# A change to a kernel

A Trainium2 kernel in Tile for eight cores. Each change is traced through the code before it is run; then its result is given, and at the end why.

## The inputs

From the reference program:

~~~python
D_MODEL = 1024
BATCH = 1
SEQ = 1024
DEPTH = 1
RET_HEADS = 4
RET_DK = 256
RET_DV = 512
RET_CHUNK = 128
RET_QK_W = RET_HEADS * RET_DK
RET_V_W = RET_HEADS * RET_DV
ATT_GROUPS = ((128, 1), (512, 4), (2048, 16))
N_ATT_GROUPS = len(ATT_GROUPS)
ATT_HEADS_PER_GROUP = 4
ATT_HEAD_DIM = 128
ATT_GROUP_W = ATT_HEADS_PER_GROUP * ATT_HEAD_DIM
N_ATT_HEADS = N_ATT_GROUPS * ATT_HEADS_PER_GROUP
REL_BUCKETS = 32
REL_MAX_DIST = 2048
D_FF = 4 * D_MODEL
N_BRANCHES = 2
RMS_EPS = 1e-6
GN_EPS = 1e-5
ROPE_BASE = 10000.0
IN_SIZES = ([RET_QK_W, RET_QK_W, RET_V_W, RET_V_W]
            + [ATT_GROUP_W] * (3 * N_ATT_GROUPS)
            + [D_MODEL] * N_BRANCHES)
IN_COLS = sum(IN_SIZES)
IN_OFFSETS = [sum(IN_SIZES[:i + 1]) for i in range(len(IN_SIZES) - 1)]
kernel_name = "hybrid_retention_dilated_attn_block"
_drawn_inputs = setup_float32
def setup_float32(seed: int = 0) -> dict:
    key = jax.random.key(0)
    ks = jax.random.split(key, 18)
    nrm = jax.random.normal
    f32 = jnp.float32
    return {
        "x": nrm(ks[0], (BATCH, SEQ, D_MODEL), f32),
        "c": nrm(ks[1], (BATCH, D_MODEL), f32),
        "w_ada": nrm(ks[2], (DEPTH, D_MODEL, 6 * D_MODEL), f32) * D_MODEL ** -0.5,
        "b_ada": nrm(ks[3], (DEPTH, 6 * D_MODEL), f32) * 0.02,
        "norm1_g": 1.0 + 0.02 * nrm(ks[4], (DEPTH, D_MODEL), f32),
        "w_in": nrm(ks[5], (DEPTH, D_MODEL, IN_COLS), f32) * D_MODEL ** -0.5,
        "rel_bias": nrm(ks[6], (REL_BUCKETS, N_ATT_HEADS), f32) * 0.5,
        "ret_gn_g": 1.0 + 0.02 * nrm(ks[7], (DEPTH, RET_V_W), f32),
        "ret_gn_b": 0.02 * nrm(ks[8], (DEPTH, RET_V_W), f32),
        "w_ret_out": nrm(ks[9], (DEPTH, RET_V_W, D_MODEL), f32) * RET_V_W ** -0.5,
        "w_att_out": nrm(ks[10], (DEPTH, ATT_GROUP_W, D_MODEL), f32) * ATT_GROUP_W ** -0.5,
        "w_o": nrm(ks[11], (DEPTH, D_MODEL, D_MODEL), f32) * D_MODEL ** -0.5,
        "norm2_g": 1.0 + 0.02 * nrm(ks[12], (DEPTH, D_MODEL), f32),
        "w_ff1": nrm(ks[13], (DEPTH, D_MODEL, D_FF), f32) * D_MODEL ** -0.5,
        "w_ff2": nrm(ks[14], (DEPTH, D_FF, D_MODEL), f32) * D_FF ** -0.5,
        "norm_f_g": 1.0 + 0.02 * nrm(ks[15], (D_MODEL,), f32),
    }
def setup_float32(seed=0):
    import zlib
    import numpy as np
    out = dict(_drawn_inputs(seed))
    spreads = {}
    factors = {'norm1_g': 5.291,
     'ret_gn_g': 21.418,
     'ret_gn_b': 21.525,
     'norm2_g': 13.749,
     'norm_f_g': 21.063,
     'rel_bias': 14.762}
    for name, (base, spread) in spreads.items():
        noise = np.random.default_rng([zlib.crc32(name.encode()), seed]).standard_normal(out[name].shape)
        drawn = base * np.exp(spread * noise) if base else spread * noise
        out[name] = __import__('jax').numpy.asarray(drawn.astype(out[name].dtype))
    for name, factor in factors.items():
        out[name] = (out[name] * factor).astype(out[name].dtype)
    return out
def setup_inputs():
    return {k: jnp.asarray(v).astype(jnp.bfloat16) for k, v in setup_float32(0).items()}
~~~

## The kernel

This version passes the check below. Parts that the changes do not touch are left out, as marked.

~~~python
import contextlib
import math
import numpy as np
import ml_dtypes
from concourse import mybir, bass
from concourse.libnrt import PhysicalAddress, get_dma_mask_from_physical, logical_to_physical_core_id
BF = mybir.dt.bfloat16
F32 = mybir.dt.float32
AF = mybir.ActivationFunctionType
ALU = mybir.AluOpType
AX = mybir.AxisListType
G8 = [list(range(8))]
NEG = -1e30
POOL = mybir.EngineType.Pool
MANUAL = True
def input_shard_spec():
    return {
        "w_ff1": (None, None, "hbm"),
        "w_ff2": (None, "hbm", None),
    }
def _bucket(dist):
    d = np.maximum(dist, 1).astype(np.float32)
    large = 16 + (np.log(d / np.float32(16)) / np.float32(math.log(2048 / 16)) * np.float32(16)).astype(np.int32)
    large = np.minimum(large, 31)
    return np.where(dist < 16, dist, large)
R1N, R2N = 1152, 384
def _consts():
    bf = ml_dtypes.bfloat16
    oh = np.zeros((33, R1N + 2 * R2N), np.float32)
    def fill(col, bucket_dist, valid):
        if valid:
            oh[int(_bucket(np.array([bucket_dist]))[0]), col] = 1.0
        else:
            oh[32, col] = NEG
    for y in range(R1N):
        m = 639 - y
        fill(y, m, 0 <= m <= 128)
    for y in range(R2N):
        m = 255 - y
        fill(R1N + y, m * 4, 0 <= m <= 128)
        fill(R1N + R2N + y, (m // 4) * 16, m >= 0 and m % 4 == 0 and m // 4 <= 128)
    ident = np.eye(128, dtype=np.float32)
    J = ident[::-1]
    caus = (np.arange(128)[None, :] >= np.arange(128)[:, None]).astype(np.float32)
    cst = np.concatenate([ident, J, caus, np.ones((128, 128), np.float32)], axis=1)
    rot = np.zeros((8, 128, 4, 512), np.float32)
    flag = np.zeros((8, 128, 1), np.float32)
# ... lines 48 to 50 left out
    for r in range(8):
        p, h = r % 2, r // 2
        lg = np.log1p(-(2.0 ** (-5.0 - h)))
        ang = (np.float32(1) * (p * 512 + i).astype(np.float32))[None, :] * inv.astype(np.float32)[:, None]
        c, s = np.cos(ang.astype(np.float64)), np.sin(ang.astype(np.float64))
        qd, kd = np.exp(lg * (i - 256)), np.exp(lg * (256 - i)) / 16.0
        rot[r, :, 0], rot[r, :, 1] = c * qd, s * qd
        rot[r, :, 2], rot[r, :, 3] = c * kd, s * kd
        flag[r] = math.exp(lg * 512) if p else 0.0
        hm[r] = 0.0 if p else NEG
    return oh.astype(bf), cst.astype(bf), rot.astype(bf), np.concatenate([flag, hm], axis=2)
def _target(arm, tr):
    lg = int(arm.logical)
    ph = logical_to_physical_core_id(lg - lg % 8 + tr, arm.node_id_4, trn_type="TRN2")
    return PhysicalAddress.from_phys(ph), get_dma_mask_from_physical(arm.pa.phys, ph)
def _mask0(r):
    ph = [logical_to_physical_core_id(i, 0, trn_type="TRN2") for i in (r, 0)]
    return get_dma_mask_from_physical(*ph)
def kernel(tc, ins, outs):
    nc = tc.nc
    PE, DV, AC, GP, SY = nc.tensor, nc.vector, nc.scalar, nc.gpsimd, nc.sync
    pid = nc.partition_id()
    p_ = pid % 2
    h_ = pid // 2
    x = ins["x"][0]
    w_in = ins["w_in"][0].rearrange("(k p) c -> p k c", p=128)
    w_ada = ins["w_ada"][0].rearrange("(k p) c -> p k c", p=128)
    oh_d, cst_d, rot_d, fh_d = [nc.inline_tensor(a, name=n) for a, n in zip(_consts(), ["c_oh", "c_cst", "c_rot", "c_fh"])]
    rscr = nc.dram_tensor("rscr", (1, R1N + 2 * R2N), BF)
    with contextlib.ExitStack() as es:
        P = es.enter_context(tc.sbuf_pool(name="keep", bufs=1))
        pmm = es.enter_context(tc.psum_pool(name="pmm", bufs=5))
        ph1 = contextlib.ExitStack()
        psx_cm = contextlib.ExitStack()
        psx = psx_cm.enter_context(tc.psum_pool(name="psx", bufs=1))
        sb = ph1.enter_context(tc.sbuf_pool(name="ph1", bufs=1))
        if MANUAL:
            es.enter_context(tc.manual_schedule())
        def mm():
            return pmm.tile([128, 512], F32, name="mm", tag="mm")
        def tr(n=512):
            return pmm.tile([128, n], BF, name="tr", tag="mm")
        hist = []
        def load(out, in_, depth=4):
            i = SY.dma_start(out=out, in_=in_)
            i = getattr(i, "ins", i)
            if len(hist) >= depth:
                tc.add_manual_dep(i, hist[len(hist) - depth].name, mybir.DependencyInfo(mybir.DependencyClass.Sync, mybir.DependencyReason.DATA), reason="queue depth")
            hist.append(i)
        crow = sb.tile([1, 1024], BF, name="crow")
        AC.dma_start(out=crow[:], in_=ins["c"][:, :])
        xh = sb.tile([128, 4, 1024], BF, name="xh", tag="xh")
        wad1 = sb.tile([128, 8, 256], BF, name="wad1", tag="wad1")
        for i in range(2):
            SY.dma_start(out=xh[:, 2 * i:2 * i + 2, :], in_=x[bass.ds(p_ * 512 + i * 256, 256), :].rearrange("(b p) c -> p b c", p=128))
            if i == 0:
                SY.dma_start(out=wad1[:], in_=w_ada[:, :, bass.ds(pid * 256, 256)])
        cst = P.tile([128, 512], BF, name="cst")
        vrow = sb.tile([56, 128], BF, name="vrow")
        AC.dma_start(out=cst[:], in_=cst_d[:, :])
        AC.dma_start(out=vrow[0:48, :], in_=ins["b_ada"][0].rearrange("(k p) -> k p", p=128))
        AC.dma_start(out=vrow[48:56, :], in_=ins["norm1_g"][0].rearrange("(k p) -> k p", p=128))
        ident, J, caus, ones = cst[:, 0:128], cst[:, 128:256], cst[:, 256:384], cst[:, 384:512]
        vrow2 = sb.tile([24, 128], BF, name="vrow2")
        fh = P.tile([128, 2], F32, name="fh")
        flag, hm = fh[:, 0:1], fh[:, 1:2]
        oh = sb.tile([33, R1N + 2 * R2N], BF, name="oh", tag="oh")
        rb = sb.tile([33, 3], BF, name="rb")
        DV.memset(rb[:], 1.0)
        def small_loads(n):
            if n == 0:
                SY.dma_start(out=oh[:], in_=oh_d[:, :])
                SY.dma_start(out=rb[0:32, :].unsqueeze(2), in_=ins["rel_bias"].rearrange("b (g h) -> b g h", g=3)[:, :, bass.ds(h_, 1)])
                return
            SY.dma_start(out=fh[:], in_=fh_d[bass.ds(pid, 1)].rearrange("o p a -> (o p) a"))
            for r0, ap, n in ((0, ins["norm2_g"][0], 8), (8, ins["ret_gn_g"][0, bass.ds(h_ * 512, 512)], 4),
                              (12, ins["ret_gn_b"][0, bass.ds(h_ * 512, 512)], 4), (16, ins["norm_f_g"][:], 8)):
                SY.dma_start(out=vrow2[r0:r0 + n, :], in_=ap.rearrange("(k p) -> k p", p=128))
        mhalf = P.tile([128, 2], F32, name="mhalf")
        DV.memset(mhalf[:], -0.5)
        one1 = P.tile([1, 1], BF, name="one1")
        DV.memset(one1[:], 1.0)
        wt = P.tile([128, 512], BF, name="wt")
        DV.memset(wt[:], 0.25)
        warm = P.tile([128, 1], F32, name="warm")
        AC.activation(warm[:], mhalf[:, 0:1], AF.Tanh)
        watt = P.tile([128, 8, 9, 128], BF, name="watt", tag="RA")
        wret = P.tile([128, 8, 1536], BF, name="wret", tag="RB")
        ATT0 = 6144
        order = [(1, 1), (2, 1), (0, 1), (1, 2), (2, 2), (0, 2), (0, 0), (1, 0), (2, 0)]
        slot = {gp: n for n, gp in enumerate(order)}
        def load_att(gp):
            g, part = gp
            load(watt[:, :, slot[gp], :], w_in[:, :, bass.ds(h_ * 128 + (ATT0 + (3 * g + part) * 512), 128)])
        cps = mm()
        for k in range(8):
            PE.matmul(cps[:, k:k + 1], crow[:, k * 128:(k + 1) * 128], one1[:], start=True, stop=True)
        th = sb.tile([128, 8], F32, name="th")
        AC.activation(th[:], cps[:, 0:8], AF.Tanh, scale=0.5)
        sc = P.tile([128, 8], BF, name="sc")
        DV.scalar_tensor_tensor(sc[:], th[:], 1.0, cps[:, 0:8], ALU.add, ALU.mult)
        def keep_warm(n, cols=512):
            m = psx.tile([128, 1536], F32, name="S", tag="S")
            for _ in range(n):
                PE.matmul(m[:, 0:cols], wt[:, 0:128], wt[:, 0:cols], start=True, stop=True)
        keep_warm(10)
        vc = P.tile([128, 56], F32, name="vc")
        vc2 = P.tile([128, 24], F32, name="vc2")
        def modulation_mm(w, ntile, name):
            m = mm()
            for j in range(ntile):
                for k in range(8):
                    PE.matmul(m[:, j:j + 1], w[:, k, j * 128:(j + 1) * 128], sc[:, k:k + 1], start=(k == 0), stop=(k == 7))
            mine = P.tile([128, ntile], F32, name="modmine" + name)
            def out():
                i = DV.tensor_scalar(mine[:], m[:, 0:ntile], 0.5, None, ALU.mult)
                return getattr(i, "ins", i)
            return mine, out
        def modulation_gather(mine, dst, stream):
            with tc.collective(replica_groups=G8, shared_outs=[dst], sems=1, stream=stream) as cc:
                inc = cc.remote_dma_broadcast_einops(dst, mine[:], remote_sem=cc.sems[0], repeat="R p f -> S p R f")
                cc.wait_inc(cc.sems[0], inc, acquire=[dst])
        sqt = [P.tile([128, 1024], BF, name="sq%d" % i) for i in range(2)]
        ssx = sb.tile([128, 4], F32, name="ssx")
        rsx = sb.tile([128, 4], F32, name="rsx")
        def x_sq(i):
            AC.activation(sqt[0][:], xh[:, 2 * i, :], AF.Square, scale=1.0 / 32, accum_out=ssx[:, 2 * i:2 * i + 1])
            DV.scalar_tensor_tensor(sqt[1][:], xh[:, 2 * i + 1, :], 1.0 / 1024, xh[:, 2 * i + 1, :], ALU.mult, ALU.mult, accum_out=ssx[:, 2 * i + 1:2 * i + 2])
            GP.tensor_scalar(ssx[:, 2 * i:2 * i + 2], ssx[:, 2 * i:2 * i + 2], 1e-6, None, ALU.add)
            GP.tensor_tensor(rsx[:, 2 * i:2 * i + 2], ssx[:, 2 * i:2 * i + 2], mhalf[:, 0:2], ALU.pow)
        def x_scale(b, eng):
            if eng == "v":
                DV.tensor_scalar(xh[:, b, :], xh[:, b, :], rsx[:, b:b + 1], None, ALU.mult)
            else:
                AC.mul(xh[:, b, :], xh[:, b, :], rsx[:, b:b + 1])
        mod1 = P.tile([128, 8, 2], F32, name="mod1")
        with tc.collective(replica_groups=G8, shared_outs=[mod1[:]], sems=1, stream="m1") as cc:
            x_sq(0)
            mine, gate = modulation_mm(wad1, 2, "m1")
            hist += [gate()] * 4
            inc = cc.remote_dma_broadcast_einops(mod1[:], mine[:], remote_sem=cc.sems[0], repeat="R p f -> S p R f")
            x_scale(0, "v")
            x_scale(1, "v")
            x_sq(1)
            cc.wait_inc(cc.sems[0], inc, acquire=[mod1[:]])
        load_att(order[0])
        load_att(order[1])
        vps = tr(56)
        PE.transpose(vps[:], vrow[:], ident[0:56, 0:56])
        AC.copy(vc[:], vps[:])
        hT = sb.tile([128, 8, 512], BF, name="hT")
        m1b = P.tile([128, 16], F32, name="m1b")
        A1 = P.tile([128, 8], F32, name="A1")
        B1 = m1b
        def affine(eng, out, in_, a, b):
            if eng == "v":
                DV.tensor_scalar(out, in_, a, b, ALU.mult, ALU.add)
            else:
                AC.activation(out, in_, AF.Identity, scale=a, bias=b)
        korder = (0, 4, 1, 5, 2, 6, 3, 7)
        def x_T(i):
            ts = [tr(1024), tr(1024)]
            for b in range(2):
                for k in korder:
                    PE.transpose(ts[k // 4][:, (k % 4) * 256 + b * 128:(k % 4) * 256 + (b + 1) * 128], xh[:, 2 * i + b, k * 128:(k + 1) * 128], ident)
            return ts
        def x_affine(i, ts):
            for k in korder:
                affine("va"[k // 4], hT[:, k, i * 256:(i + 1) * 256], ts[k // 4][:, (k % 4) * 256:(k % 4 + 1) * 256], A1[:, k:k + 1], B1[:, k:k + 1])
        def k_half(g, i, m):
            for n, k in enumerate(korder):
                PE.matmul(m[:, i * 256:(i + 1) * 256], watt[:, k, slot[(g, 1)], :], hT[:, k, i * 256:(i + 1) * 256], start=(n == 0), stop=(n == 7))
        ts0 = x_T(0)
        keep_warm(4)
        DV.tensor_tensor(m1b[:], mod1[:].rearrange("p r f -> p (r f)"), vc[:, 0:16], ALU.add)
        DV.scalar_tensor_tensor(A1[:], m1b[:, 8:16], 1.0, vc[:, 48:56], ALU.add, ALU.mult)
        x_affine(0, ts0)
        mk = [mm()]
        k_half(1, 0, mk[0])
        x_scale(2, "v")
        x_scale(3, "v")
        ts1 = x_T(1)
        x_affine(1, ts1)
        mk.append(mm())
        k_half(2, 0, mk[1])
        for gp in order[2:5]:
            load_att(gp)
        small_loads(0)
        load_att(order[5])
        small_loads(1)
        for gp in order[6:9]:
            load_att(gp)
        xo = P.tile([128, 1024], BF, name="xo")
        for q in range(2):
            load(xo[64 * q:64 * q + 64, :], x[bass.ds(pid * 64 + 512 * q, 64), :])
        load(wret[:, :, 256:512], w_in[:, :, bass.ds(h_ * 256 + 1024, 256)])
        rot = sb.tile([128, 4, 512], BF, name="rot")
        load(rot[:], rot_d[bass.ds(pid, 1)].rearrange("o p a b -> (o p) a b"))
        rrow = sb.tile([1, R1N + 2 * R2N], BF, name="rrow", tag="rrow")
        def bias_rows():
            rps = psx.tile([128, 1536], F32, name="S", tag="S")
            for (c0, n) in ((0, 512), (512, 512), (1024, 128)):
                PE.matmul(rps[0:1, c0:c0 + n], rb[:, 0:1], oh[:, c0:c0 + n], start=True, stop=True)
            DV.tensor_copy(rrow[:, 0:1152], rps[0:1, 0:1152])
            for g in (1, 2):
                c0 = R1N + (g - 1) * R2N
                rps2 = mm()
                PE.matmul(rps2[0:1, 0:R2N], rb[:, g:g + 1], oh[:, c0:c0 + R2N], start=True, stop=True)
                AC.copy(rrow[:, c0:c0 + R2N], rps2[0:1, 0:R2N])
            SY.dma_start(out=rscr[:, :], in_=rrow[:])
        M1 = sb.tile([128, 4, 640], BF, name="M1")
        M23 = sb.tile([128, 2, 256], BF, name="M23")
        rs = rscr[:, :]
        def overlap(off, pstep, n):
            return bass.AP(tensor=rs.tensor, offset=off, ap=[[pstep, 128], [1, n]])
        def bias_tiles():
            for g in range(2):
                SY.dma_start(out=M23[:, g, :], in_=overlap(R1N + g * R2N, 1, 256))
            for r in range(4):
                SY.dma_start(out=M1[:, r, :], in_=overlap(3 - r, 4, 640))
            DV.tensor_scalar(M1[:, :, 0:128], M1[:, :, 0:128], hm, None, ALU.add)
            DV.tensor_scalar(M23[:, :, 0:128], M23[:, :, 0:128], hm, None, ALU.add)
        def proj_T(w, hh, n=512):
            m = mm()
            for k in range(8):
                PE.matmul(m[:, 0:n], w(k), hh[:, k, :], start=(k == 0), stop=(k == 7))
            return m
        evn = [0]
        def evac(out, in_, scale=None, eng=None):
            evn[0] += 1
            if eng is None:
                eng = "v" if evn[0] % 2 else "a"
            if eng == "v":
                if scale is None:
                    DV.tensor_copy(out, in_)
                else:
                    DV.tensor_scalar(out, in_, scale, None, ALU.mult)
            else:
                if scale is None:
                    AC.copy(out, in_)
                else:
                    AC.mul(out, in_, scale)
        kvsend = sb.tile([128, 2304], BF, name="kvsend")
        kvrecv = sb.tile([128, 2304], BF, name="kvrecv")
        k1own = sb.tile([128, 512], BF, name="k1own")
        v1own = sb.tile([128, 4, 128], BF, name="v1own")
        for j, (g, dst) in enumerate(((1, kvsend[:, 0:512]), (2, kvsend[:, 512:1024]), (0, k1own[:]))):
            if j < 2:
                k_half(g, 1, mk[j])
            else:
                mk.append(mm())
                for n, k in enumerate(korder):
                    PE.matmul(mk[2][:], watt[:, k, slot[(g, 1)], :], hT[:, k, :], start=(n == 0), stop=(n == 7))
            evac(dst, mk[j][:], eng="vav"[j])
        evac(kvsend[:, 2048:2176], k1own[:, 384:512])
        hTv = hT[:].rearrange("p k (l r) -> p k r l", r=4)
        for r in range(4):
            m = mm()
            for k in range(8):
                PE.matmul(m[:, 0:256], hTv[:, k, r, :], watt[:, k, 3:5, :].rearrange("p a b -> p (a b)"), start=(k == 0), stop=(k == 7))
            evac(kvsend[:, 1024 + r * 256:1024 + (r + 1) * 256], m[:, 0:256])
            if r == 1:
                bias_rows()
                t = tr(24)
                PE.transpose(t[:], vrow2[:], ident[0:24, 0:24])
                DV.tensor_copy(vc2[:], t[:])
        for b in (3, 0, 1, 2):
            m = mm()
            for k in range(8):
                PE.matmul(m[:, 0:128], hT[:, k, b * 128:(b + 1) * 128], watt[:, k, 5, :], start=(k == 0), stop=(k == 7))
            evac(v1own[:, b, :], m[:, 0:128])
            if b == 3:
                evac(kvsend[:, 2176:2304], v1own[:, 3, :])
        def exchange(dst, src, stream):
            with tc.collective(replica_groups=G8, shared_outs=[dst], sems=1, stream=stream) as cc:
                for arm in tc.SwitchCoreId([POOL], n=256):
                    pa, mask = _target(arm, (int(arm.logical) % 8) ^ 1)
                    cc.remote_dma(dst, src, remote_sem=cc.sems[0], pid=pa.pnc, routing_id=pa.rid, dma_engine_mask=mask)
                    cc.wait_inc(cc.sems[0], bin(mask).count("1"), acquire=[dst])
        exchange(kvrecv[:], kvsend[:], "kv")
        for n in range(2):
            load(wret[:, :, 512 + 256 * n:768 + 256 * n], w_in[:, :, bass.ds(h_ * 512 + 2048 + 256 * n, 256)])
            if n == 0:
                bias_tiles()
                load(wret[:, :, 0:256], w_in[:, :, bass.ds(h_ * 256, 256)])
        for n in range(2):
            load(wret[:, :, 1024 + 256 * n:1280 + 256 * n], w_in[:, :, bass.ds(h_ * 512 + 4096 + 256 * n, 256)])
        wad2 = sb.tile([128, 8, 512], BF, name="wad2", tag="xh")
        for n in range(2):
            load(wad2[:, :, 256 * n:256 * n + 256], w_ada[:, :, bass.ds(pid * 512 + 2048 + 256 * n, 256)])
        wg = P.tile([128, 8, 2048], BF, name="wg", tag="R1")
        for n in range(8):
            load(wg[:, :, n * 256:(n + 1) * 256], w_in[:, :, 10752 + n * 256:10752 + (n + 1) * 256])
        wao = P.tile([128, 4, 1024], BF, name="wao")
        for n in range(2):
            load(wao[:, :, 512 * n:512 * n + 512], ins["w_att_out"][0].rearrange("(k p) c -> p k c", p=128)[:, :, 512 * n:512 * n + 512])
        aq = sb.tile([128, 3, 512], BF, name="aq", tag="rrow")
        for g in range(3):
            m = proj_T(lambda k, g=g: watt[:, k, slot[(g, 0)], :], hT)
            evac(aq[:, g, :], m[:, ::-1], 128 ** -0.5)
        ysend = sb.tile([128, 8, 5, 64], BF, name="ysend")
        yrecv = P.tile([128, 8, 5, 64], BF, name="yrecv")
        ySa = ysend[:, :, 4, :].rearrange("p s (l r) -> p s l r", r=4)
        es_, dens, pTs = {}, {}, {}
        def att_scores(r):
            S = psx.tile([128, 1536], F32, name="S", tag="S")
            q = [aq[:, g, :].rearrange("p (l r) -> p r l", r=4)[:, 3 - r, :] for g in range(3)]
            def kk(buf, g):
                return buf[:, (g - 1) * 512:g * 512].rearrange("p (l r) -> p r l", r=4)[:, r, :]
# ... lines 360 to 366 left out
            nm = sb.tile([128, 2], F32, name="nm", tag="nm", bufs=2)
            DV.tensor_tensor_reduce(S[:, 0:640], S[:, 0:640], M1[:, r, :], -1.0, 3e38, ALU.add, ALU.min, nm[:, 0:1])
            DV.tensor_tensor_reduce(S[:, 640:1152], S[:, 640:1152], M23[:].rearrange("p a b -> p (a b)"), -1.0, nm[:, 0:1], ALU.add, ALU.min, nm[:, 1:2])
            e = sb.tile([128, 1152], BF, name="e", tag="e", bufs=2)
            den = sb.tile([128, 1], F32, name="den", tag="den", bufs=2)
            AC.activation(e[:], S[:, 0:1152], AF.Exp, scale=-1.0, bias=nm[:, 1:2], accum_out=den[:])
            es_[r], dens[r] = e, den
        band = ((0, 32), (0, 64), (32, 96), (64, 128), (96, 128))
        boff = (0, 32, 96, 160, 224)
        def att_norm(r):
            e, den = es_[r], dens[r]
            DV.reciprocal(den[:], den[:])
            DV.tensor_scalar(e[:], e[:], den[:], None, ALU.mult)
        def att_T(r):
            e = es_[r]
            pT = sb.tile([128, 768], BF, name="pT", tag="pT", bufs=2)
            t = tr(512)
            for c in range(4):
                PE.transpose(t[:, c * 128:(c + 1) * 128], e[:, 640 + c * 128:768 + c * 128], J)
            evac(pT[:, 0:512], t[:], eng="v")
            t = tr(256)
            for c, (l0, l1) in enumerate(band):
                PE.matmul(t[:, boff[c]:boff[c] + l1 - l0], e[:, c * 128:(c + 1) * 128], J[:, l0:l1], is_transpose=True)
            evac(pT[:, 512:768], t[:], eng="a")
            pTs[r] = pT
        def att_AV(r):
            o, pT = mm(), pTs[r]
            for c in range(4):
                b_, g = (kvrecv, kvsend)[c % 2], c // 2
                v = b_[:, 1024 + r * 256 + g * 128:1024 + r * 256 + (g + 1) * 128]
                PE.matmul(o[:, 0:128], v, pT[:, c * 128:(c + 1) * 128], start=(c == 0), stop=False)
            for c, (l0, l1) in enumerate(band):
                v = v1own[:, c - 1, :] if c else kvrecv[:, 2176:2304]
                PE.matmul(o[:, l0:l1], v, pT[:, 512 + boff[c]:512 + boff[c] + l1 - l0], start=False, stop=(c == 4))
            DV.tensor_copy(ySa[:, :, :, r], o[:, 0:128].rearrange("p (s l) -> p s l", s=8))
        def rotary_mm(w0):
            a = []
            for t in range(2):
                m = proj_T(lambda k, t=t: wret[:, k, w0 + t * 128:w0 + (t + 1) * 128], hT)
                s = sb.tile([128, 512], BF, name="rt", tag="rt", bufs=4)
                AC.copy(s[:], m[:])
                a.append(s)
            return a
        def rotary_mul(a, out, ci, o):
            c, s = rot[:, ci, :], rot[:, ci + 1, :]
            u, v, op = ((c, s, ALU.subtract), (s, c, ALU.add))[o]
            t1 = sb.tile([128, 512], BF, name="rt1", tag="rt1", bufs=2)
            t2 = sb.tile([128, 512], BF, name="rt2", tag="rt2", bufs=2)
            DV.tensor_tensor(t1[:], a[0][:], u, ALU.mult)
            DV.tensor_tensor(t2[:], a[1][:], v, ALU.mult)
            DV.tensor_tensor(out[:, o, :], t1[:], t2[:], op)
        rkT = sb.tile([128, 2, 512], BF, name="rkT")
        rqT = sb.tile([128, 2, 512], BF, name="rqT")
        rv = sb.tile([128, 4, 512], BF, name="rv")
        rkn = sb.tile([128, 4, 256], BF, name="rkn")
        stsend = sb.tile([128, 2, 512], BF, name="stsend")
        strecv = sb.tile([128, 2, 512], BF, name="strecv")
        st0 = sb.tile([128, 2, 512], BF, name="st0")
        sgg = sb.tile([128, 4, 512], BF, name="sgg", tag="oh")
        sgb = sb.tile([128, 4, 512], BF, name="sgb", tag="wad1")
        def ret_v(b):
            m = mm()
            for k in range(8):
                PE.matmul(m[:], hT[:, k, b * 128:(b + 1) * 128], wret[:, k, 512:1024], start=(k == 0), stop=(k == 7))
            evac(rv[:, b, :], m[:])
        def ret_kT():
            for b2 in range(2):
                t = tr(512)
                for b in (2 * b2, 2 * b2 + 1):
                    for d in range(2):
                        PE.transpose(t[:, (b % 2) * 256 + d * 128:(b % 2) * 256 + (d + 1) * 128], rkT[:, d, b * 128:(b + 1) * 128], ident)
                evac(rkn[:, 2 * b2:2 * b2 + 2, :].rearrange("p a b -> p (a b)"), t[:])
        def ret_state():
            for d in range(2):
                m = mm()
                for b in range(4):
                    PE.matmul(m[:], rkn[:, b, d * 128:(d + 1) * 128], rv[:, b, :], start=(b == 0), stop=(b == 3))
                evac(stsend[:, d, :], m[:])
        gt = {}
        def ret_g_tanh(t4):
            m = gm0[t4] = proj_T(lambda k: wret[:, k, 1024 + t4 * 128:1024 + (t4 + 1) * 128], hT)
            gt[t4] = sb.tile([128, 512], BF, name="tt", tag="tt", bufs=2)
            def act():
                AC.activation(gt[t4][:], m[:], AF.Tanh, scale=0.5)
            return act
        def ret_g_post(t4):
            sg = sb.tile([128, 512], BF, name="sg", tag="sg", bufs=2)
            DV.scalar_tensor_tensor(sg[:], gt[t4][:], 1.0, gm0[t4][:], ALU.add, ALU.mult)
            DV.tensor_scalar(sgg[:, t4, :], sg[:], gnh[:, t4:t4 + 1], None, ALU.mult)
            DV.tensor_scalar(sgb[:, t4, :], sg[:], gnh[:, 4 + t4:5 + t4], None, ALU.mult)
        gm0 = {}
        sT = {}
        def ret_scores(jb):
            m = mm()
            n = 512 - 128 * jb
            for d in range(2):
                PE.matmul(m[:, 0:n], rkT[:, d, jb * 128:(jb + 1) * 128], rqT[:, d, jb * 128:512], start=(d == 0), stop=(d == 1))
            s = sb.tile([128, n], BF, name="sT%d" % jb)
            DV.tensor_tensor(s[:, 0:128], m[:, 0:128], caus, ALU.mult)
            if n > 128:
                AC.copy(s[:, 128:n], m[:, 128:n])
            sT[jb] = s
        gnh = P.tile([128, 8], F32, name="gnh")
        outs_, rons = {}, {}
        def ret_out(ib):
            m = pm3.tile([128, 512], F32, name="ro", tag="ro") if ib else mm()
# ... lines 473 to 477 left out
            st = sb.tile([128, 6], F32, name="bst", tag="bst", bufs=2)
            DV.bn_stats(st[:], m[:])
            mv = sb.tile([128, 2], F32, name="mv", tag="mv", bufs=2)
            DV.bn_aggr(mv[:], st[:])
            rs_ = sb.tile([128, 4], F32, name="rs_", tag="rs_", bufs=2)
            GP.tensor_scalar(rs_[:, 1:2], mv[:, 1:2], 1e-5, None, ALU.add)
            GP.tensor_tensor(rs_[:, 0:1], rs_[:, 1:2], mhalf[:, 0:1], ALU.pow)
            GP.tensor_scalar(rs_[:, 2:3], mv[:, 0:1], -1.0, None, ALU.mult)
            GP.tensor_tensor(rs_[:, 3:4], rs_[:, 2:3], rs_[:, 0:1], ALU.mult)
            outs_[ib] = (m, rs_)
        def ret_norm(ib):
            m, rs_ = outs_[ib]
            ron = sb.tile([128, 512], BF, name="ron", tag="ron", bufs=2)
            AC.activation(ron[:], m[:], AF.Identity, scale=rs_[:, 0:1], bias=rs_[:, 3:4])
            rons[ib] = ron
        def ret_fin(ib, ron):
            t = tr(512)
            for d in range(4):
                PE.transpose(t[:, d * 128:(d + 1) * 128], ron[:, d * 128:(d + 1) * 128], ident)
            cs = slice(ib * 128, (ib + 1) * 128)
            yt = sb.tile([128, 4, 128], BF, name="yt", tag="yt", bufs=2)
            DV.tensor_tensor(yt[:], t[:].rearrange("p (d i) -> p d i", d=4), sgg[:, :, cs], ALU.mult)
            DV.tensor_tensor(ysend[:, 2 * ib:2 * ib + 2, 0:4, :].rearrange("p s d i -> p d s i"), yt[:].rearrange("p d (s i) -> p d s i", s=2),
                             sgb[:, :, cs].rearrange("p d (s i) -> p d s i", s=2), ALU.add)
        DV.tensor_scalar(gnh[:], vc2[:, 8:16], 0.5, None, ALU.mult)
        sso = P.tile([128, 2], F32, name="sso")
        xon = sqt[1]
        hoT = P.tile([128, 8, 128], BF, name="hoT")
        xoT = P.tile([128, 8, 128], BF, name="xoT")
        def own_T(src, q):
            t = tr(512)
            for j in range(4):
                k = 4 * q + j
                PE.transpose(t[:, j * 128:(j + 1) * 128], src[:, k * 128:(k + 1) * 128], ident)
            return t
        AC.activation(sqt[0][:], xo[:], AF.Square, accum_out=sso[:, 0:1])
        DV.tensor_scalar(sso[:, 0:1], sso[:, 0:1], 1.0 / 1024, 1e-6, ALU.mult, ALU.add)
        GP.tensor_tensor(sso[:, 1:2], sso[:, 0:1], mhalf[:, 0:1], ALU.pow)
        DV.tensor_scalar(xon[:], xo[:], sso[:, 1:2], None, ALU.mult)
        def own_norm():
            for q in range(2):
                t = own_T(xon, q)
                for j in range(4):
                    k = 4 * q + j
                    affine("va"[q], hoT[:, k, :], t[:, j * 128:(j + 1) * 128], A1[:, k:k + 1], B1[:, k:k + 1])
        a = rotary_mm(256)
        att_scores(0)
# ... lines 525 to 550 left out
        mod2 = P.tile([128, 8, 4], F32, name="mod2")
        mine2, m2out = modulation_mm(wad2, 4, "m2")
        att_norm(2)
        att_T(2)
# ... lines 555 to 562 left out
        pm3 = pm3_cm.enter_context(tc.psum_pool(name="pm3", bufs=3, reuse_waits="tile"))
        DV.tensor_scalar(st0[:], strecv[:], flag, None, ALU.mult)
        ret_g_post(1)
        t2 = ret_g_tanh(2)
# ... lines 567 to 582 left out
        tg = P.tile([128, 16, 128], BF, name="tg")
        gm = {}
        def gates(q, half):
            if half == 0:
                gm[q] = mm()
            m = gm[q]
            for j in range(2 * half, 2 * half + 2):
                ct = 4 * q + j
                for k in range(8):
                    PE.matmul(m[:, j * 128:(j + 1) * 128], wg[:, k, ct * 128:(ct + 1) * 128], hoT[:, k, :], start=(k == 0), stop=(k == 7))
            if half == 1:
                AC.activation(tg[:, 4 * q:4 * q + 4, :].rearrange("p a b -> p (a b)"), m[:], AF.Tanh, scale=0.5)
        ret_norm(2)
        ret_fin(1, rons[1])
# ... lines 597 to 601 left out
        ret_fin(3, rons[3])
        with tc.collective(replica_groups=G8, shared_outs=[yrecv[:]], sems=1, stream="y") as cc:
            inc = cc.remote_dma_broadcast_einops(yrecv[:].rearrange("p r t a -> p r (t a)"), ysend[:].rearrange("p s t a -> p s (t a)"), remote_sem=cc.sems[0], rearrange="R p S f -> S p R f")
            cc.wait_inc(cc.sems[0], inc, acquire=[yrecv[:]])
        modulation_gather(mine2, mod2[:], "m2")
        gates(1, 1)
        for q in range(2):
            t = own_T(xo, q)
            evac(xoT[:, 4 * q:4 * q + 4, :].rearrange("p a b -> p (a b)"), t[:], eng="va"[q])
        for q in (2, 3):
            gates(q, 0)
            gates(q, 1)
        identf = P.tile([64, 64], F32, name="identf")
        DV.tensor_copy(identf[:], ident[0:64, 0:64])
        onesf = P.tile([64, 128], F32, name="onesf")
        DV.memset(onesf[:], 1.0)
        epsc = P.tile([128, 1], F32, name="epsc")
        DV.memset(epsc[:], 1e-6)
        AC.activation(warm[:], epsc[:], AF.Sqrt)
        m2b = P.tile([128, 32], F32, name="m2b")
        A2 = P.tile([128, 8], F32, name="A2")
        g1h = P.tile([128, 8], F32, name="g1h")
        B2, g2, gf = m2b[:, 8:16], m2b[:, 24:32], vc2[:, 16:24]
        def mod2_use():
            DV.tensor_tensor(m2b[:], mod2[:].rearrange("p r f -> p (r f)"), vc[:, 16:48], ALU.add)
            DV.tensor_scalar(g1h[:], m2b[:, 0:8], 0.5, None, ALU.mult)
            DV.scalar_tensor_tensor(A2[:], m2b[:, 16:24], 1.0, vc2[:, 0:8], ALU.add, ALU.mult)
        pm3_cm.close()
        ph1.close()
        sb = es.enter_context(tc.sbuf_pool(name="ph2", bufs=1, reuse_waits="tile"))
# ... lines 632 to 634 left out
        wro = [P.tile([128, 16, 512], BF, name="wro%d" % n, tag=t) for n, t in enumerate(("RA", "RB"))]
# ... lines 636 to 638 left out
        wo = sb.tile([128, 8, 1024], BF, name="wo")
        for n in range(4):
            load(wo[:, :, 256 * n:256 * n + 256], ins["w_o"][0].rearrange("(k p) c -> p k c", p=128)[:, :, 256 * n:256 * n + 256])
        wf1 = sb.tile([128, 8, 2048], BF, name="wf1")
        for n in range(8):
            load(wf1[:, :, n * 256:(n + 1) * 256], ins["w_ff1"][0].rearrange("(k p) c -> p k c", p=128)[:, :, n * 256:(n + 1) * 256])
        wf2 = P.tile([128, 16, 1024], BF, name="wf2", tag="R1")
# ... lines 646 to 648 left out
        def flat(t, c0, c1):
            return t[:, c0:c1, :].rearrange("p a b -> p (a b)")
        yr = yrecv[:]
        mg = sb.tile([128, 8, 128], BF, name="mg")
        W = [slice(0, 64), slice(64, 128)]
        x1T = sb.tile([128, 8, 128], F32, name="x1T")
        h2T = sb.tile([128, 8, 128], BF, name="h2T")
        y1 = sb.tile([128, 8, 128], BF, name="y1")
        u2s = {}
        def rstd(ss_ps, name):
            n = ss_ps.shape[0]
            r = sb.tile([n, 2], F32, name="rw" + name)
            AC.activation(r[:, 0:1], ss_ps, AF.Sqrt, scale=1.0 / 1024, bias=epsc[0:n, :])
            DV.reciprocal(r[:, 1:2], r[:, 0:1])
            return r[:, 1:2]
        def att_proj(w):
            m = mm()
            for ct in range(8):
                for h in range(4):
                    PE.matmul(m[:, ct * 64:(ct + 1) * 64], wao[:, h, ct * 128:(ct + 1) * 128], yr[:, 2 * h + w, 4, :], start=(h == 0), stop=(h == 3))
            u2 = sb.tile([128, 8, 64], BF, name="u2", tag="u2", bufs=2)
            DV.scalar_tensor_tensor(u2[:], tg[:, 8:16, W[w]], 1.0, m[:].rearrange("p (c a) -> p c a", c=8), ALU.add, ALU.mult)
            u2s[w] = u2
        def ret_proj(w, hook={}):
            for c4 in range(2):
# ... lines 674 to 684 left out
                u1 = sb.tile([128, 4, 64], BF, name="u1", tag="u1", bufs=2)
                DV.scalar_tensor_tensor(u1[:], tg[:, cs, W[w]], 1.0, m[:, 0:256].rearrange("p (c a) -> p c a", c=4), ALU.add, ALU.mult)
                DV.tensor_tensor(mg[:, cs, W[w]], u1[:], u2s[w][:, cs, :], ALU.add)
        def w_o(w, hook={}):
            sq = sb.tile([128, 8, 64], BF, name="sqw", tag="sqw", bufs=2)
# ... lines 690 to 704 left out
        def sumsq(sq, ps, cts=range(8)):
            for ct in cts:
                PE.matmul(ps, sq[:, ct, :], ones[:, 0:1], start=(ct == 0), stop=(ct == 7))
        rps = {}
        dgs = {}
        def diag(w, r):
            dgs[w] = sb.tile([64, 64], F32, name="dg%d" % w)
            DV.tensor_scalar(dgs[w][:], identf[:], r, None, ALU.mult)
        def bcast(w):
            rps[w] = pmm.tile([128, 64], F32, name="rp", tag="mm")
            PE.matmul(rps[w][:], onesf[:], dgs[w][:], start=True, stop=True)
        def h2(w):
            for n in range(2):
                ks = slice(4 * n, 4 * n + 4)
                tn = sb.tile([128, 4, 64], BF, name="tn", tag="tn", bufs=2)
                DV.tensor_tensor(tn[:], y1[:, ks, W[w]], rps[w][:].unsqueeze(1).broadcast_to([128, 4, 64]), ALU.mult)
                DV.tensor_tensor(h2T[:, ks, W[w]], tn[:], B2[:, ks].unsqueeze(2).broadcast_to([128, 4, 64]), ALU.add)
        sps = psu.tile([128, 512], F32, name="sps", tag="sps")
        uo = sb.tile([128, 16, 128], BF, name="uo")
        um = sb.tile([128, 16, 128], BF, name="um")
        def ff1(hh, u, cols, q, hook={}, per=None):
# ... lines 726 to 734 left out
            rl = sb.tile([128, per, n], BF, name="rl", tag="rl", bufs=2)
# ... lines 736 to 743 left out
        def norm_a():
            sumsq(sqA, ss[0])
            diag(0, rstd(ss[0], "a"))
        ret_proj(1, {2: norm_a, 3.5: lambda: (bcast(0), h2(0))})
        sqB = []
        def norm_b():
            sumsq(sqB[0], ss[1])
            diag(1, rstd(ss[1], "b"))
# ... lines 752 to 755 left out
        h2m = sb.tile([128, 8, 128], BF, name="h2m")
# ... lines 757 to 761 left out
        fsend = sb.tile([128, 8, 128], BF, name="fsend")
        frecv = sb.tile([128, 8, 128], BF, name="frecv")
# ... lines 764 to 777 left out
        F = [slice(0, 80), slice(80, 128)]
        HC = [slice(640, 1024), slice(0, 320), slice(320, 640)]
        orecv = [P.tile([F[i].stop - F[i].start, 8, 1024], BF, name="orecv%d" % i, tag=t) for i, t in enumerate(("RA", "RB"))]
        prow = psu.tile([128, 512], F32, name="sps", tag="sps")
        fin_state = []
        def ff2_own(w, hook={}):
            n = F[w].stop - F[w].start
            x2 = sb.tile([128, 8, n], BF, name="x2%d" % w)
            xg = sb.tile([128, 8, n], BF, name="xg%d" % w)
            sq = sb.tile([128, 8, n], BF, name="sqf%d" % w)
            to = [pm2.tile([128, 640], BF, name="to", tag="to") for _ in range(2)]
            ps = prow[0:n, w:w + 1]
            def fin(*cts):
                sumsq(sq, ps, cts)
                for ct in cts:
                    PE.transpose(to[ct // 5][0:n, (ct % 5) * 128:(ct % 5 + 1) * 128], xg[:, ct, :], ident)
# ... lines 794 to 813 left out
        def finish(w, to, ps):
            n = F[w].stop - F[w].start
            r = rstd(ps, "f%d" % w)
            os_ = sb.tile([n, 1024], BF, name="osend%d" % w)
            DV.tensor_scalar(os_[:, 0:640], to[0][0:n, :], r, None, ALU.mult)
            AC.mul(os_[:, 640:1024], to[1][0:n, 0:384], r)
            return os_
        total = sum(bin(_mask0(r)).count("1") for r in range(1, 8))
        with tc.collective(replica_groups=G8, shared_outs=[o[:] for o in orecv], sems=6, stream="out") as cc:
            def send(w, os_):
                for arm in tc.SwitchCoreId([POOL], n=256):
                    rk = int(arm.logical) % 8
                    pa, mask = _target(arm, 0)
                    if rk:
                        for n, cs in enumerate(HC):
                            cc.remote_dma(orecv[w][:, rk, cs], os_[:, cs], remote_sem=cc.sems[3 * w + n], pid=pa.pnc, routing_id=pa.rid, dma_engine_mask=mask)
                    else:
                        if w == 0:
                            cc.wait_entry_barrier(synchronizes=[orecv[0][:], orecv[1][:]])
                        for n in range(3):
                            cc.wait_inc(cc.sems[3 * w + n], total, acquire=[orecv[w][:, 1:, HC[n]]])
            toA, psA, finA = ff2_own(0)
            osA = []
            def wave_a():
                finA(*range(8))
                osA.append(finish(0, toA, psA))
                send(0, osA[0])
# ... lines 841 to 857 left out
~~~

## The check

Each version is built for the chip and then run in the instruction-level simulator with its race detector on. The run must end, and the outputs must be finite and agree with the reference within bounds. A version can fail by a data race, a semaphore race, a deadlock, NaN or inf, wrong values, a read of memory that it has not written, or a refusal by the build. The simulator fills memory that was never written with NaN and refuses most reads of bytes that still belong to an earlier tile. Tile gives a tile its slot at its first write; tiles of one tag take their slots in the order in which the code first writes them, while other ready work may be reordered; a deadlock over slots is found when the kernel is built. The race detector takes semaphore waits and drains, with what follows from them, as order. Queue order serves between TensorE's matmuls and transposes, except in the row-tile case below; on another engine it does not order a compute instruction's write after an earlier compute instruction's read, whatever the distance. It also counts as data races, when nothing orders them, two engines on one PSUM bank and 32-partition quadrant, reads included; two matmuls from different row tiles of one tiling mode into one bank and quadrant; and two Pool instructions in which different Q7 cores both read or both write the same 16 partitions, the cores being counted from each operand's start partition. A wait on an engine's compute instruction covers its earlier compute instructions. Most reads of SBUF or PSUM bytes last written under another tensor's name are refused, padding included.

## Change 1, to the kernel above

~~~diff
--- before.py
+++ after.py
@@ -101,13 +101,15 @@
         AC.dma_start(out=crow[:], in_=ins["c"][:, :])
         xh = sb.tile([128, 4, 1024], BF, name="xh", tag="xh")
         wad1 = sb.tile([128, 8, 256], BF, name="wad1", tag="wad1")
-        for i in range(2):
-            SY.dma_start(out=xh[:, 2 * i:2 * i + 2, :], in_=x[bass.ds(p_ * 512 + i * 256, 256), :].rearrange("(b p) c -> p b c", p=128))
-            if i == 0:
-                SY.dma_start(out=wad1[:], in_=w_ada[:, :, bass.ds(pid * 256, 256)])
+        def load_x(b, n):
+            SY.dma_start(out=xh[:, b:b + n, :], in_=x[bass.ds(p_ * 512 + b * 128, n * 128), :].rearrange("(b p) c -> p b c", p=128))
+        load_x(0, 2)
+        SY.dma_start(out=wad1[:], in_=w_ada[:, :, bass.ds(pid * 256, 256)])
+        load_x(2, 1)
+        load_x(3, 1)
         cst = P.tile([128, 512], BF, name="cst")
         vrow = sb.tile([56, 128], BF, name="vrow")
-        AC.dma_start(out=cst[:], in_=cst_d[:, :])
+        AC.dma_start(out=cst[:, 0:128], in_=cst_d[:, 0:128])
         AC.dma_start(out=vrow[0:48, :], in_=ins["b_ada"][0].rearrange("(k p) -> k p", p=128))
         AC.dma_start(out=vrow[48:56, :], in_=ins["norm1_g"][0].rearrange("(k p) -> k p", p=128))
         ident, J, caus, ones = cst[:, 0:128], cst[:, 128:256], cst[:, 256:384], cst[:, 384:512]
@@ -120,6 +122,7 @@
         def small_loads(n):
             if n == 0:
                 SY.dma_start(out=oh[:], in_=oh_d[:, :])
+                SY.dma_start(out=cst[:, 128:512], in_=cst_d[:, 128:512])
                 SY.dma_start(out=rb[0:32, :].unsqueeze(2), in_=ins["rel_bias"].rearrange("b (g h) -> b g h", g=3)[:, :, bass.ds(h_, 1)])
                 return
             SY.dma_start(out=fh[:], in_=fh_d[bass.ds(pid, 1)].rearrange("o p a -> (o p) a"))
@@ -153,7 +156,7 @@
             m = psx.tile([128, 1536], F32, name="S", tag="S")
             for _ in range(n):
                 PE.matmul(m[:, 0:cols], wt[:, 0:128], wt[:, 0:cols], start=True, stop=True)
-        keep_warm(10)
+        keep_warm(9)
         vc = P.tile([128, 56], F32, name="vc")
         vc2 = P.tile([128, 24], F32, name="vc2")
         def modulation_mm(w, ntile, name):
@@ -171,33 +174,20 @@
                 inc = cc.remote_dma_broadcast_einops(dst, mine[:], remote_sem=cc.sems[0], repeat="R p f -> S p R f")
                 cc.wait_inc(cc.sems[0], inc, acquire=[dst])
         sqt = [P.tile([128, 1024], BF, name="sq%d" % i) for i in range(2)]
-        ssx = sb.tile([128, 4], F32, name="ssx")
+        ssx = sb.tile([128, 5], F32, name="ssx")
         rsx = sb.tile([128, 4], F32, name="rsx")
-        def x_sq(i):
-            AC.activation(sqt[0][:], xh[:, 2 * i, :], AF.Square, scale=1.0 / 32, accum_out=ssx[:, 2 * i:2 * i + 1])
-            DV.scalar_tensor_tensor(sqt[1][:], xh[:, 2 * i + 1, :], 1.0 / 1024, xh[:, 2 * i + 1, :], ALU.mult, ALU.mult, accum_out=ssx[:, 2 * i + 1:2 * i + 2])
-            GP.tensor_scalar(ssx[:, 2 * i:2 * i + 2], ssx[:, 2 * i:2 * i + 2], 1e-6, None, ALU.add)
-            GP.tensor_tensor(rsx[:, 2 * i:2 * i + 2], ssx[:, 2 * i:2 * i + 2], mhalf[:, 0:2], ALU.pow)
-        def x_scale(b, eng):
-            if eng == "v":
-                DV.tensor_scalar(xh[:, b, :], xh[:, b, :], rsx[:, b:b + 1], None, ALU.mult)
+        def x_sq(b, eng, cs=slice(0, 1024), col=None):
+            col = b if col is None else col
+            acc = ssx[:, col:col + 1]
+            if eng == "a":
+                AC.activation(sqt[0][:, cs], xh[:, b, cs], AF.Square, scale=1.0 / 32, accum_out=acc)
             else:
-                AC.mul(xh[:, b, :], xh[:, b, :], rsx[:, b:b + 1])
-        mod1 = P.tile([128, 8, 2], F32, name="mod1")
-        with tc.collective(replica_groups=G8, shared_outs=[mod1[:]], sems=1, stream="m1") as cc:
-            x_sq(0)
-            mine, gate = modulation_mm(wad1, 2, "m1")
-            hist += [gate()] * 4
-            inc = cc.remote_dma_broadcast_einops(mod1[:], mine[:], remote_sem=cc.sems[0], repeat="R p f -> S p R f")
-            x_scale(0, "v")
-            x_scale(1, "v")
-            x_sq(1)
-            cc.wait_inc(cc.sems[0], inc, acquire=[mod1[:]])
-        load_att(order[0])
-        load_att(order[1])
-        vps = tr(56)
-        PE.transpose(vps[:], vrow[:], ident[0:56, 0:56])
-        AC.copy(vc[:], vps[:])
+                DV.scalar_tensor_tensor(sqt[1][:, cs], xh[:, b, cs], 1.0 / 1024, xh[:, b, cs], ALU.mult, ALU.mult, accum_out=acc)
+        def x_rs(b0, b1):
+            GP.tensor_scalar(ssx[:, b0:b1], ssx[:, b0:b1], 1e-6, None, ALU.add)
+            GP.tensor_tensor(rsx[:, b0:b1], ssx[:, b0:b1], mhalf[:, 0:b1 - b0], ALU.pow)
+        def x_scale(b):
+            DV.tensor_scalar(xh[:, b, :], xh[:, b, :], rsx[:, b:b + 1], None, ALU.mult)
         hT = sb.tile([128, 8, 512], BF, name="hT")
         m1b = P.tile([128, 16], F32, name="m1b")
         A1 = P.tile([128, 8], F32, name="A1")
@@ -207,33 +197,57 @@
                 DV.tensor_scalar(out, in_, a, b, ALU.mult, ALU.add)
             else:
                 AC.activation(out, in_, AF.Identity, scale=a, bias=b)
-        korder = (0, 4, 1, 5, 2, 6, 3, 7)
+        korder = (0, 4, 1, 2, 5, 3, 6, 7)
+        kslot = {k: (k // 4, k % 4) for k in range(8)}
         def x_T(i):
-            ts = [tr(1024), tr(1024)]
+            ts = [pmm.tile([128, 4, 256], BF, name="tx", tag="mm"), pmm.tile([128, 4, 256], BF, name="tx", tag="mm")]
             for b in range(2):
                 for k in korder:
-                    PE.transpose(ts[k // 4][:, (k % 4) * 256 + b * 128:(k % 4) * 256 + (b + 1) * 128], xh[:, 2 * i + b, k * 128:(k + 1) * 128], ident)
+                    t, n = kslot[k]
+                    PE.transpose(ts[t][:, n, b * 128:(b + 1) * 128], xh[:, 2 * i + b, k * 128:(k + 1) * 128], ident)
             return ts
         def x_affine(i, ts):
             for k in korder:
-                affine("va"[k // 4], hT[:, k, i * 256:(i + 1) * 256], ts[k // 4][:, (k % 4) * 256:(k % 4 + 1) * 256], A1[:, k:k + 1], B1[:, k:k + 1])
+                t, n = kslot[k]
+                affine("va"[t], hT[:, k, i * 256:(i + 1) * 256], ts[t][:, n, :], A1[:, k:k + 1], B1[:, k:k + 1])
         def k_half(g, i, m):
             for n, k in enumerate(korder):
                 PE.matmul(m[:, i * 256:(i + 1) * 256], watt[:, k, slot[(g, 1)], :], hT[:, k, i * 256:(i + 1) * 256], start=(n == 0), stop=(n == 7))
+        mod1 = P.tile([128, 8, 2], F32, name="mod1")
+        load_att(order[0])
+        with tc.collective(replica_groups=G8, shared_outs=[mod1[:]], sems=1, stream="m1") as cc:
+            x_sq(0, "a")
+            x_sq(1, "v")
+            x_rs(0, 2)
+            mine, gate = modulation_mm(wad1, 2, "m1")
+            hist += [gate()] * 4
+            inc = cc.remote_dma_broadcast_einops(mod1[:], mine[:], remote_sem=cc.sems[0], repeat="R p f -> S p R f")
+            x_scale(0)
+            x_scale(1)
+            x_sq(2, "a")
+            x_sq(3, "a", slice(0, 512))
+            x_sq(3, "v", slice(512, 1024), 4)
+            cc.wait_inc(cc.sems[0], inc, acquire=[mod1[:]])
+        x_rs(2, 3)
+        GP.tensor_tensor(ssx[:, 3:4], ssx[:, 3:4], ssx[:, 4:5], ALU.add)
+        x_rs(3, 4)
+        vps = tr(56)
+        PE.transpose(vps[:], vrow[:], ident[0:56, 0:56])
+        DV.tensor_copy(vc[:], vps[:])
         ts0 = x_T(0)
-        keep_warm(4)
+        keep_warm(2)
         DV.tensor_tensor(m1b[:], mod1[:].rearrange("p r f -> p (r f)"), vc[:, 0:16], ALU.add)
         DV.scalar_tensor_tensor(A1[:], m1b[:, 8:16], 1.0, vc[:, 48:56], ALU.add, ALU.mult)
         x_affine(0, ts0)
         mk = [mm()]
         k_half(1, 0, mk[0])
-        x_scale(2, "v")
-        x_scale(3, "v")
+        x_scale(2)
+        x_scale(3)
         ts1 = x_T(1)
         x_affine(1, ts1)
         mk.append(mm())
         k_half(2, 0, mk[1])
-        for gp in order[2:5]:
+        for gp in order[1:5]:
             load_att(gp)
         small_loads(0)
         load_att(order[5])
~~~

### Trace

1. The diff, hunk by hunk.
   - Loads: `xh` arrives as `load_x(0, 2)`, `load_x(2, 1)`, `load_x(3, 1)`; `cst` columns 0:128 load early.
   - `small_loads(0)` now loads `cst[:, 128:512]`.
   - `keep_warm(10)` becomes 9.
   - `ssx` widens to 5 columns; `x_sq` works per block with an engine, column slice and accumulator column; `x_rs` holds the two Pool steps; `x_scale` is always on VectorE. The old m1 collective block, two `load_att` calls and the `vps` copy leave this place.
   - `korder` is permuted, `kslot` appears, and the `x_T` tiles become `[128, 4, 256]` BF in tag "mm".
   - The m1 block returns later, with `load_att(order[0])` ahead of it; block 3's square is split over two engines; the `vc` copy moves to VectorE; `keep_warm(4)` becomes 2.
   - The loop after `k_half(2, 0, mk[1])` runs over `order[1:5]` instead of `order[2:5]`.

2. `load_x`. For b=0, n=2 the source is rows p_*512 to +256, into `xh[:, 0:2, :]`. For b=2 it is +256 to +384, and for b=3 it is +384 to +512. Together blocks 0 to 3 are covered once, and they agree with the old i*256 offsets. Each source is rearranged to [128, n, 1024], which matches its destination.

3. `cst` split. Is any of J, `caus` or `ones` (columns 128:512) read before `small_loads(0)`? The printed readers are `att_T` (J), `ret_scores` (`caus`) and `sumsq` (`ones`), all called after that point. The reads before it are `ident[0:56, 0:56]` for `vps` and `ident` in `x_T`, both inside 0:128. The destination column ranges 0:128 and 128:512 meet without a gap, so every column has a writer before its reader.

4. Squares. `x_sq(0, "a")` writes ssx column 0 and `x_sq(1, "v")` column 1; `x_rs(0, 2)` turns both into rsx 0:2 with `mhalf[:, 0:2]`. Block 2 goes to column 2. Block 3's first half goes to column 3 through Square with scale 1/32, a sum divided by 1024, and its second half to column 4 with factor 1/1024. Then `x_rs(2, 3)`, the add of column 4 into column 3, and `x_rs(3, 4)` give each row its 1e-6 once. Is column 4 written before the Pool add? Yes, by `x_sq(3, "v", slice(512, 1024), 4)`, earlier in the code, with the dependence tracked by the scheduler. All operands are SBUF and start at partition 0, so each Pool core stays on its own 16 partitions. The Trainium skill's warning about consecutive Pool instructions concerns partitions that a different core wrote; that does not arise here.

5. Scratch overlap. `x_sq(2, "a")` writes all of `sqt[0]` and `x_sq(3, "a", ...)` writes 0:512 of it again, both on ScalarE; nothing reads these values before they are overwritten. The VectorE half writes `sqt[1][:, 512:1024]`. These are tracked tile accesses, and no value is lost.

6. m1 collective. Pool now reaches `cc.wait_inc` before `x_rs(2, 3)` rather than after the block-2 work. The increments come from the broadcasts of `mine`, which need `modulation_mm(wad1, ...)`, `sc` and `gate()`. None of these needs rsx columns 2 or 3. No circle of waits forms from that move.

7. `hist`. `load_att(order[0])` runs with an empty list, so it has no depth wait. Then `hist += [gate()] * 4` makes length 5. The next load finds `hist[5 - 4]`, the gate; the following ones take `hist[2]`, `hist[3]`, `hist[4]`, still the gate; the one at length 9 takes `hist[5]`, the load of `order[1]`. Every index names an earlier instruction, so no forward wait arises.

8. PSUM. `[128, 4, 256]` BF is 2048 bytes per partition, one bank, as the old `tr(1024)` was. Writes in tag "mm" with 5 slots: `cps`, m1's `m`, `vps`, the two `tx`, then `mk[0]` on the `cps` slot, the second pair of `tx` on those of `m` and `vps`, and `mk[1]` on the slot of the first `tx`. Each earlier tile has had its last reader placed before. In `x_T`, k=0 opens tile 0 and k=4 opens tile 1, which matches creation order. VectorE reads t=0 and ScalarE t=1, in separate banks. `korder` (0, 4, 1, 2, 5, 3, 6, 7) holds all eight values once, and `start` and `stop` go by n, so sums are complete.

9. `vps` to `vc`. VectorE reads bf16 in PSUM and writes fp32 in SBUF; the Trainium skill allows PSUM reads of any dtype at an element-aligned address. `vc` columns 0:16 and 48:56 are then written before the `m1b` and `A1` steps.

10. `watt` slots. `order` begins `(1, 1), (2, 1), (0, 1)`, so `slot[(1, 1)]` is 0 and `slot[(2, 1)]` is 1. `load_att(order[0])` fills `watt[:, :, 0, :]` before the collective, and `k_half(1, 0, mk[0])` reads slot 0: covered. Next in the code is `k_half(2, 0, mk[1])`, whose stationary operand is `watt[:, k, slot[(g, 1)], :]`, that is slot 1, for k = 0, 4, 1, ..., 7. Who wrote slot 1? The old text had `load_att(order[1])` after the collective; the diff removes it. The only remaining load is the first trip of `for gp in order[1:5]`, printed after `k_half(2, 0, mk[1])`.

11. Could the scheduler place that load ahead of the read? Dependences are taken from the order in which the code records accesses. The matmuls read slot 1 first and the DMA writes it later, so the edge is a write after a read: the load waits for the eight matmuls. Manual scheduling, which fixes only each engine's own order, does not change this. `watt` is the first tile of tag "RA" in `keep`, and only its slot 0 is written by then, so slot 1 holds bytes that were never written, NaN in the simulator. The read is certain on every core and schedule. Its sums would go into columns 0:256 of `mk[1]`, then into `kvsend[:, 512:1024]`, the keys of group 2.

12. Weighing. Loads, constants, squares, collective and banks close. The finding is a matmul that reads `watt` slot 1 before its only load. Since the load is ordered behind the read, it is not a race, and there is no waiting circle. The same event would also spread NaN into the scores, but the unwritten read is met first. The forecast is a failure by a read of memory never written, at `k_half(2, 0, mk[1])`.

Verdict before the run: it reads memory that it has not written, or goes out of bounds (chance of passing: 3 in 100).

### Result

The version read memory that it had not written, or went out of bounds.

~~~text
concourse.bass_interp.WorkerFailure: Worker process crashed during simulation: 2 (exit code 1), 3 (exit code 1), 4 (exit code 1), 5 (exit code 1), 6 (exit code 1), 7 (exit code 1), 8 (exit code 1)
Worker 2 raised RuntimeError: Attempt to read data for sbuf tensor watt_141 (id: 19) accessed memory that's uninitialized
(The other workers' errors are in this exception's `raised`, and on stderr.)
~~~

## Trying a fix

Steps 10 and 11 already found this: worker 2's refused read of `watt_141` is slot 1, read by `k_half(2, 0, mk[1])`. A repair must record `load_att(order[1])` before that read; its old place after the m1 block keeps the early `load_att(order[0])`.

~~~diff
--- before.py
+++ after.py
@@ -229,4 +229,5 @@
             x_sq(3, "v", slice(512, 1024), 4)
             cc.wait_inc(cc.sems[0], inc, acquire=[mod1[:]])
+        load_att(order[1])
         x_rs(2, 3)
         GP.tensor_tensor(ssx[:, 3:4], ssx[:, 3:4], ssx[:, 4:5], ALU.add)
@@ -248,5 +249,5 @@
         mk.append(mm())
         k_half(2, 0, mk[1])
-        for gp in order[1:5]:
+        for gp in order[2:5]:
             load_att(gp)
         small_loads(0)
~~~

Slot 1 gains its one writer before its first reader, and the shortened loop still loads slots 2 to 4, so all nine slots are written once. `hist` keeps the same sequence of entries, and the load waits for the gate, which needs only `wad1` and `sc`, both loaded or computed earlier. No buffer grows. A fault elsewhere in the change that the refused read hid is the remaining risk, and the trace's other steps give little sign of one. Chance of passing: 90 in 100.

The patched version passed the check.

The run confirms that slot 1 of `watt` is written before its read, and the build and simulator accept the rest of the change; the patched version was not run on a chip. The patch cures the fault. It gives up only the later place of `load_att(order[1])`, which returns to its position after the m1 block. The early `load_att(order[0])` stays. Directly before `k_half(2, 0, mk[1])` would be another place to mend. The first hunk supplies the missing load; the second only drops what would be a second load of slot 1. They were not run apart.

## Why change 1 failed

Two rules decide it: dependences follow the order in which the code records accesses, and the check refuses a read of memory that was not written. In the kernel before the change, `load_att(order[1])` stood before `x_T(0)` and protected the same call. A chip would be harmed too: the matmuls would use whatever bytes the slot held, so half of the group 2 keys in `kvsend[:, 512:1024]` would be wrong.

The trace in hindsight. Steps 10 and 11 decided it, and they hold.

Step 6 is false in "Pool now reaches `cc.wait_inc` before `x_rs(2, 3)` rather than after the block-2 work". By default `cc.wait_inc` executes nothing and holds no engine; later accesses to `mod1` on this core wait for the count, so Pool has no such wait there in either version. Its finding of no circle stands.

The patched version keeps the changes examined in steps 2 to 9, so its pass settles those doubts for the simulator. The entries of `hist` stay in the sequence that step 7 gives, since no other `load` stands between the two places of `load_att(order[1])`.

To carry over. When a change moves loads into a later loop or widens that loop's range, map each slot index to its first reader and check that the load is still recorded before that read; a load recorded after it is ordered behind it.
